# A change to a kernel

A Trainium2 kernel in Tile. Each change is traced through the code before it is run; then its result is given, and at the end why.

## The inputs

From the reference program:

~~~python
D_MODEL = 2048
BATCH = 1
SEQ = 512
DEPTH = 2
D_MIX = D_MODEL
CONV_W = D_MIX // 4
CONV_K = 3
SB_HEADS = 8
SB_HD = 128
SB_W = SB_HEADS * SB_HD
SB_BLOCK = 128
GLA_HEADS = 4
GLA_W = D_MIX - CONV_W - SB_W
GLA_DV = GLA_W // GLA_HEADS
GLA_DK = GLA_DV // 2
GLA_LR = 16
GLA_TAU = 16.0
GLA_CHUNK = 64
EPS = 1e-6
IN_SPLITS = (CONV_W,) * 4 + (SB_W,) * 4 + (GLA_HEADS * GLA_DK,) * 2 + (GLA_W,) * 2 + (GLA_LR,)
N_IN = sum(IN_SPLITS)
kernel_name = "hybrid_conv_stickbreak_gla_parallel"
_drawn_inputs = setup_inputs
def setup_inputs(seed: int = 0) -> dict:
    key = jax.random.key(seed)
    ks = jax.random.split(key, 12)
    f32 = jnp.float32
    n = lambda k, shape: jax.random.normal(k, shape, f32)
    x = n(ks[0], (BATCH, SEQ, D_MODEL))
    norm_g = 1.0 + 0.02 * n(ks[1], (DEPTH, D_MODEL))
    w_in = n(ks[2], (DEPTH, D_MODEL, N_IN)) * D_MODEL ** -0.5
    conv_w = n(ks[3], (DEPTH, CONV_K, CONV_W)) * CONV_K ** -0.5
    conv_b = 0.02 * n(ks[4], (DEPTH, CONV_W))
    sb_qn_g = 1.0 + 0.02 * n(ks[5], (DEPTH, SB_HD))
    sb_kn_g = 1.0 + 0.02 * n(ks[6], (DEPTH, SB_HD))
    gla_w_up = n(ks[7], (DEPTH, GLA_LR, GLA_HEADS * GLA_DK)) * GLA_LR ** -0.5
    gla_b_up = 0.02 * n(ks[8], (DEPTH, GLA_HEADS * GLA_DK))
    gla_on_g = 1.0 + 0.02 * n(ks[9], (DEPTH, GLA_DV))
    w_out = n(ks[10], (DEPTH, D_MIX, D_MODEL)) * (D_MIX ** -0.5) * 0.5
    return {"x": x, "norm_g": norm_g, "w_in": w_in, "conv_w": conv_w, "conv_b": conv_b,
            "sb_qn_g": sb_qn_g, "sb_kn_g": sb_kn_g, "gla_w_up": gla_w_up, "gla_b_up": gla_b_up,
            "gla_on_g": gla_on_g, "w_out": w_out}
def setup_inputs(seed=0):
    import zlib
    import numpy as np
    out = dict(_drawn_inputs(seed))
    spreads = {}
    factors = {'norm_g': 4.135,
     'conv_b': 26.472,
     'sb_qn_g': 35.278,
     'sb_kn_g': 35.661,
     'gla_b_up': 63.602,
     'gla_on_g': 64.0}
    for name, (base, spread) in spreads.items():
        noise = np.random.default_rng([zlib.crc32(name.encode()), seed]).standard_normal(out[name].shape)
        drawn = base * np.exp(spread * noise) if base else spread * noise
        out[name] = __import__('jax').numpy.asarray(drawn.astype(out[name].dtype))
    for name, factor in factors.items():
        out[name] = (out[name] * factor).astype(out[name].dtype)
    return out
~~~

## The kernel

This version passes the check below. Parts that the changes do not touch are left out, as marked.

~~~python
import concourse.bass as bass
import concourse.tile as tile
from concourse import bass_isa, mybir
from concourse._compat import with_exitstack
F32 = mybir.dt.float32
F16 = mybir.dt.float16
BF16 = mybir.dt.bfloat16
I32 = mybir.dt.int32
U8 = mybir.dt.uint8
AF = mybir.ActivationFunctionType
ALU = mybir.AluOpType
AX = mybir.AxisListType
LNEXP = "natural_log_exp_and_others"
PSUM = bass.MemoryType.PSUM
DRAM = bass.MemoryType.DRAM
P = 128
EPS = 1e-6
TAU = 16.0
XBITS = 7.0
RED = bass_isa.ReduceOp
MAGIC = 12582912.0
CV_H, CV_B, CV_C, CV_G = 0, 512, 1024, 1536
SB_Q, SB_K, SB_V, SB_G = 2048, 3072, 4096, 5120
GL_Q, GL_K, GL_V, GL_G, GL_LR = 6144, 6400, 6656, 7168, 7680
CHUNKS = ((((3, 0), (2, 512)), (3, 2)), (((0, 0), (1, 128)), (0, 1)))
SEVEN = {"gla": (), "conv0": (1,), "sb": (1,2), "conv1": (0,), "out": (2, 3, 4, 5, 6)}
@with_exitstack
def hybrid_trunk(ctx, tc, x, norm_g, w_in, conv_w, conv_b, sb_qn_g, sb_kn_g,
                 gla_w_up, gla_b_up, gla_on_g, w_out, out):
    nc = tc.nc
    V, S, G, T = nc.vector, nc.scalar, nc.gpsimd, nc.tensor
    depth, D = norm_g.shape
    seq = x.shape[1]
    KT = D // P
    NT = seq // P
    HK = KT // 2
    GW = 256
    LR = 16
    GX = GW + LR
    QK4 = HK // 2
    WT = QK4 * GX
    NG = D // GW
    const = ctx.enter_context(tc.tile_pool(name="const", bufs=1))
    stage = ctx.enter_context(tc.tile_pool(name="stage", bufs=4))
    wpool = ctx.enter_context(tc.tile_pool(name="wpool", bufs=6))
    big = ctx.enter_context(tc.tile_pool(name="big", bufs=2))
    work = ctx.enter_context(tc.tile_pool(name="work", bufs=2))
    small = ctx.enter_context(tc.tile_pool(name="small", bufs=2))
    psp = ctx.enter_context(tc.tile_pool(name="psp", bufs=3, space=PSUM))
    psz = ctx.enter_context(tc.tile_pool(name="psz", bufs=2, space=PSUM))
    psm = ctx.enter_context(tc.tile_pool(name="psm", bufs=1, space=PSUM))
    dram = ctx.enter_context(tc.tile_pool(name="dram", bufs=1, space=DRAM))
    uid = [0]
    def nm(s):
        uid[0] += 1
        return f"{s}_{uid[0]}"
    def sm(n, tag, bufs=None):
        return small.tile([P, n], F32, tag=tag, name=nm(tag), bufs=bufs)
    def wk(shape, tag, bufs=None, dt=F32):
        return work.tile(shape, dt, tag=tag, name=nm(tag), bufs=bufs)
    def newbig(tag, shape, dt):
        return big.tile(shape, dt, tag="big", name=nm(tag))
    def bank(pool, tag):
        return pool.tile([P, 512], F32, tag=tag, name=nm("ps" + tag))
    def bank2():
        return psz.tile([P, 2, 512], F32, tag="z", name=nm("psz"))
    S.preload_act_table_set(LNEXP)
    xin = x.rearrange("b s d -> (b s) d")
    xs = dram.tile([seq, D], F32, tag="xs", name="xs")
    mixd = dram.tile([KT, P, seq], F32, tag="mixd", name="mixd")
    xt = [newbig("x", [P, 2, D], F32) for _ in range(2)]
    def xload(t):
        nc.sync.dma_start(xt[t // 2][:, t % 2, :], xin[t * P:(t + 1) * P, :])
    grow = wk([4, D // 4], "e")
    nc.sync.dma_start(grow, norm_g[0].rearrange("(r c) -> r c", r=4))
    ngr = const.tile([P, depth, KT], F32, tag="ngr", name="ngr")
    S.dma_start(ngr, norm_g.rearrange("l (p k) -> p l k", k=KT))
    xload(0)
    order = tc.manual_schedule(engines={mybir.EngineType.DVE, mybir.EngineType.Activation})
    order.__enter__()
    ones = const.tile([P, 1], F32, tag="ones", name="ones")
    V.memset(ones, 1.0)
    epst = const.tile([P, 1], F32, tag="epst", name="epst")
    V.memset(epst, EPS)
    colno = wk([P, P], "th", 2)
    V.tensor_tensor_scan(colno, ones.to_broadcast([P, P]), ones.to_broadcast([P, P]), -1.0, ALU.mult, ALU.add)
    parno = wk([P, 32], "raw")
    V.transpose(parno, colno[:, :32])
    for q in range(1, 4):
        qs = slice(32 * q, 32 * q + 32)
        V.tensor_scalar(parno[qs], parno[qs], 32.0 * q, None, ALU.add)
    pno = parno[:, :1]
    ident = const.tile([P, P], F32, tag="ident", name="ident")
    V.tensor_scalar(ident, colno, pno, None, ALU.is_equal)
    LEV = [64, 32, 16, 8, 4, 2, 1, 0]
    masks = const.tile([P, len(LEV), P], U8, tag="masks", name="masks")
    def make_masks():
        bits = wk([P, 2, P], "e", dt=I32)
        V.tensor_copy(bits[:, 0, :], colno)
        V.tensor_copy(bits[:, 1, :], pno.to_broadcast([P, P]))
        V.tensor_tensor(bits[:, 0, :], bits[:, 0, :], bits[:, 1, :], ALU.bitwise_xor)
        far = bits[:, 1, :].bitcast(F32)
        V.tensor_copy(far, bits[:, 0, :])
        V.tensor_scalar(bits[:, 1, :], bits[:, 1, :], 0x7F800000, None, ALU.bitwise_and)
        for li, h in enumerate(LEV):
            V.tensor_scalar(masks[:, li, :], far, float(h), None, ALU.is_equal)
    avg = const.tile([P, 1], F32, tag="avg", name="avg")
    G.memset(avg, 1.0 / P)
    HT = P // 2
    def gains(l):
        gb = [wk([P, D // 2], "g") for _ in range(2)]
        for h in range(2):
            S.dma_start(gb[h], norm_g[l, h * (D // 2):(h + 1) * (D // 2)].partition_broadcast(P))
        return gb
    NP = depth * (12 + 4 + 1 + 1 + 2 + 1)
    prow = wk([NP, P], "e")
    base = {}
    rows = []
    r = 0
    for nm_, ap, n in (
        ("cw", conv_w.rearrange("l j (k c) -> (l j k) c", c=P), depth * 12),
        ("cb", conv_b.rearrange("l (k c) -> (l k) c", c=P), depth * 4),
# ... lines 123 to 130 left out
    par = const.tile([P, NP], F32, tag="par", name="par")
    def pcol(k, i):
        return par[:, base[k] + i:base[k] + i + 1]
    def allmax(src, n, tag):
        gm = sm(n, tag + "gm")
        G.partition_all_reduce(gm, src, P, RED.absmax)
        return gm
    def pow2(dst, m, lift, tag):
        c = sm(dst.shape[-1], tag + "pc")
        V.tensor_scalar(c, m, 2.0 ** -90, None, ALU.max)
        V.tensor_scalar(c.bitcast(I32), c.bitcast(I32), 0x7F800000, None, ALU.bitwise_and)
        V.tensor_scalar(dst, c, 2.0 ** lift, None, ALU.mult)
    def rsqrt(dst, src, scale, n, tag):
        r0 = sm(n, tag + "r0")
        S.activation(r0, src, AF.Ln, scale=scale, bias=epst)
        S.activation(r0, r0, AF.Exp, scale=-0.5)
        m = sm(n, tag + "rm")
        V.tensor_scalar(m, src, scale, EPS, ALU.mult, ALU.add)
        t = sm(n, tag + "rt")
        V.scalar_tensor_tensor(t, r0, -0.5, r0, ALU.mult, ALU.mult)
        V.tensor_tensor(t, t, m, ALU.mult)
        V.scalar_tensor_tensor(dst, t, 1.5, r0, ALU.add, ALU.mult)
    identb = const.tile([P, P], BF16, tag="identb", name="identb")
    V.tensor_copy(identb, ident)
    gb = []
    g3 = wk([4, 3, D // 4], "qp", 1, BF16)
    def gain_bits(i):
        S.activation(g3[:, i, :], grow, AF.Copy)
        if i < 2:
            V.tensor_tensor(grow, grow, g3[:, i, :], ALU.subtract)
    gps_ = [bank2(), bank2()]
    def spread(h):
        for a in range(2):
            r = 2 * h + a
            for i in range(3):
                T.matmul(gps_[h][:, a, :], identb[:4, r:r + 1].to_broadcast([4, P]), g3[:, i, :], start=i == 0,
                         stop=i == 2)
    def gain_copy(h):
        gb.append(wk([P, D // 2], "g"))
        S.activation(gb[h], gps_[h].rearrange("p a c -> p (a c)"), AF.Copy)
    xun = const.tile([P, depth], F32, tag="xun", name="xun")
    kg = const.tile([P, depth, P], F32, tag="kg", name="kg")
    zun = const.tile([P, depth], F32, tag="zun", name="zun")
    nzun = const.tile([P, depth], F32, tag="nzun", name="nzun")
    nbu = const.tile([P, depth, 2], F32, tag="nbu", name="nbu")
    onmax = const.tile([P, depth], F32, tag="onmax", name="onmax")
    gmx = sm(depth, "gmx")
    gain_bits(0)
    V.tensor_reduce(gmx, ngr, AX.X, ALU.max, apply_absolute_value=True)
    gps = bank(psm, "m")
    T.transpose(gps[:depth, :P], gmx, ident)
    gtop = sm(depth + 1, "gtop")
    gain_bits(1)
# ... lines 184 to 186 left out
    V.tensor_reduce(gtop[:depth, depth:], gps[:depth, :P], AX.X, ALU.max)
    V.tensor_scalar(gtop[:depth, :depth], ident[:depth, :depth], gtop[:depth, depth:], None, ALU.mult)
    T.matmul(gps[:, P:P + depth], ones[:depth].to_broadcast([depth, P]), gtop[:depth, :depth], start=True, stop=True)
    pow2(xun, gps[:, P:P + depth], -XBITS, "x")
    xsc = const.tile([P, depth], F32, tag="xsc", name="xsc")
    xub = const.tile([P, depth], F32, tag="xub", name="xub")
    V.tensor_scalar(xub, xun.bitcast(I32), 1.0, (50 - 127 - MAGIC) * 2.0 ** 23, ALU.mult, ALU.add)
    V.tensor_scalar(xsc.bitcast(I32), xun.bitcast(I32), -1.0, float(254 << 23), ALU.mult, ALU.add)
    negi = wk([P, P], "ga", dt=F16)
    V.tensor_scalar(negi, ident, -1.0, None, ALU.mult)
    cmask = const.tile([P, P], BF16, tag="cmask", name="cmask")
    V.tensor_scalar(cmask, colno, pno, -1e30, ALU.is_ge, ALU.mult)
    def layer_consts():
        pps = bank(psm, "m")
        T.transpose(pps[:, :NP], prow, ident[:NP, :NP])
        V.tensor_copy(par, pps[:, :NP])
        for l in range(depth):
            V.tensor_reduce(onmax[:, l:l + 1], pcol("on", l), AX.X, ALU.max, apply_absolute_value=True)
            V.tensor_scalar(onmax[:, l:l + 1], onmax[:, l:l + 1], float(P) ** 0.5, None, ALU.mult)
            gq = sm(2, "kg")
            V.scalar_tensor_tensor(gq[:, 0:1], pcol("qn", l), float(P) ** -0.5, pcol("kn", l), ALU.mult, ALU.mult)
            V.tensor_scalar(gq[:, 1:2], allmax(gq[:, 0:1], 1, "k"), 2.0 ** -20, None, ALU.max)
            pow2(zun[:, l:l + 1], gq[:, 1:2], -20.0, "k")
            V.tensor_scalar(nzun[:, l:l + 1], zun[:, l:l + 1], -1.0, None, ALU.mult)
            V.reciprocal(gq[:, 1:2], zun[:, l:l + 1])
            dg = wk([P, P], "e")
            V.tensor_scalar(gq[:, 0:1], gq[:, 0:1], gq[:, 1:2], 2.0 ** -10, ALU.mult, ALU.mult)
            V.tensor_scalar(dg, ident, gq[:, 0:1], None, ALU.mult)
            T.matmul(pps[:, (l + 1) * P:(l + 2) * P], ones.to_broadcast([P, P]), dg, start=True, stop=True)
            V.tensor_copy(kg[:, l, :], pps[:, (l + 1) * P:(l + 2) * P])
            V.tensor_scalar(nbu[:, l, :], par[:, base["bu"] + 2 * l:base["bu"] + 2 * l + 2], -1.0, None, ALU.mult)
    specs = []
    modes = []
    def plan(l, src, cols, seven):
        specs.append((l, src, cols))
        modes.append(seven)
    for l in range(depth):
        for n, cols in enumerate(([(GL_V, GW)], [(GL_V + GW, GW), (GL_LR, LR)], [(GL_Q, GW)], [(GL_K, GW)],
                                  [(GL_G, GW)], [(GL_G + GW, GW)])):
            plan(l, w_in, cols, n in SEVEN["gla"])
        for j in range(2):
            if j:
                for jj in range(4):
                    for n, c0 in ((2, SB_Q), (3, SB_K), (0, SB_V), (1, SB_G)):
                        plan(l, w_in, [(c0 + jj * GW, GW)], n in SEVEN["sb"])
            for n, c0 in enumerate((CV_H, CV_C, CV_G, CV_B)):
                plan(l, w_in, [(c0 + j * GW, GW)], n in SEVEN["conv1" if j else "conv0"])
        for gi in range(NG):
            plan(l, w_out, [(gi * GW, GW)], gi in SEVEN["out"])
    ratio = {}
    loaded = {}
    cursor = [0]
    def load(i):
        with tc.high_priority():
            load_(i)
    staged, peak, scales = {}, {}, {}
    def junk(n):
        return wk([P, HK * GW], "junk", 1, dt=U8)[:, :n]
    def fetch(i):
        l, src, cols = specs[i]
        staged[i] = st = []
        for h in range(2):
            s_ = stage.tile([P, HK, GW], F32, tag="st", name=nm("st"))
            c0 = cols[0][0]
            nc.sync.dma_start(
                s_, src[l, h * HK * P:(h + 1) * HK * P, c0:c0 + GW].rearrange("(k p) n -> p k n", p=P))
            st.append(s_)
        if len(cols) > 1:
            c0, w = cols[1]
            staged[i, 2] = s_ = wk([P, KT, LR], "ga")
            nc.sync.dma_start(s_, src[l, :, c0:c0 + w].rearrange("(k p) n -> p k n", p=P))
    def wmax(i, h):
        if h == 0:
            peak[i] = sm(2 + len(specs[i][2]) // 2, "wm")
        S.activation(junk(HK * GW).rearrange("p (k n) -> p k n", k=HK), staged[i][h], AF.Square,
                     accum_out=peak[i][:, h:h + 1])
        if h and len(specs[i][2]) > 1:
            S.activation(junk(KT * LR).rearrange("p (k n) -> p k n", k=KT), staged[i, 2], AF.Square,
                         accum_out=peak[i][:, 2:3])
    def wscale(i):
        l, src, cols = specs[i]
        m = sm(1, "wq")
        if i:
# ... lines 270 to 274 left out
            V.tensor_scalar(m, gm[:, 0:1], gm[:, 1:2], 2.0 ** -120, ALU.add, ALU.max)
        else:
            ps = bank(psm, "m")[:, :1]
            pk = peak.pop(i)
            for j, (a, b) in enumerate(((ones, pk[:, 0:1]), (ones, pk[:, 1:2]), (pk[:, 2:3], pk[:, 2:3]))):
                T.matmul(ps, a.to_broadcast([P, P]), b, start=j == 0, stop=j == 2)
            V.tensor_scalar(m, ps, 2.0 ** -120, None, ALU.max)
        V.tensor_scalar(m, m.bitcast(I32), 2.0 ** -24, MAGIC, ALU.mult, ALU.add)
        sc = sm(1, "ws")
        V.tensor_scalar(sc.bitcast(I32), m, -(2.0 ** 23), (MAGIC + 204) * 2.0 ** 23, ALU.mult, ALU.add)
        u = sm(1, "wu", bufs=6)
        V.tensor_scalar(u.bitcast(I32), m, 2.0 ** 23, ratio[l] if src is w_out else xub[:, l:l + 1],
                        ALU.mult, ALU.add)
        loaded[i] = ([], u)
        scales[i] = sc
    def wtile(i):
        w = wpool.tile([P, 2, WT], F16, tag="w", name=nm("w"))
        loaded[i][0].append(w)
        return w
    def wpeak0(part):
        if part == 0:
            peak[0] = sm(3, "wm0")
        if part < 2:
            ks = slice(0, HK) if part == 0 else slice(HK // 2, HK)
            n = (ks.stop - ks.start) * GW
            S.activation(junk(n).rearrange("p (k n) -> p k n", n=GW), staged[0][part][:, ks, :GW], AF.Square,
                         accum_out=peak[0][:, part:part + 1])
        else:
            V.tensor_reduce(peak[0][:, 2:3], staged[0][1][:, :HK // 2, :GW], AX.XY, ALU.max,
                            apply_absolute_value=True)
    def quarter(i, q, hl):
        n = sum(c[1] for c in specs[i][2])
        return loaded[i][0][q][:, hl, :QK4 * n].rearrange("p (k n) -> p k n", n=n)
    def staged4(i, q):
        return staged[i][q // 2][:, (q % 2) * QK4:(q % 2 + 1) * QK4, :]
    def whi0(h, q, eng):
        wtile(0)
        hi = quarter(0, 2 * h + q, 0)
        if eng is S:
            S.activation(hi, staged4(0, 2 * h + q), AF.Copy, scale=scales[0])
        else:
            V.tensor_scalar(hi, staged4(0, 2 * h + q), scales[0], None, ALU.mult)
    his = {}
    los = {}
    def whi(i, q):
        wtile(i)
        if len(specs[i][2]) > 1:
            S.activation(quarter(i, q, 0)[:, :, GW:], staged[i, 2][:, q * QK4:(q + 1) * QK4, :], AF.Copy,
                         scale=scales[i])
        his.setdefault(i, []).append(S.activation(quarter(i, q, 0)[:, :, :GW], staged4(i, q), AF.Copy, scale=scales[i]))
    def wlo(i, q):
        hi, lo = (quarter(i, q, h) for h in range(2))
        los[i] = V.scalar_tensor_tensor(lo[:, :, :GW], staged4(i, q), scales[i], hi[:, :, :GW], ALU.mult, ALU.subtract)
        if len(specs[i][2]) > 1:
            V.scalar_tensor_tensor(lo[:, :, GW:], staged[i, 2][:, q * QK4:(q + 1) * QK4, :], scales[i], hi[:, :, GW:],
                                   ALU.mult, ALU.subtract)
    def right(i):
        a, b = (staged[i][0][:, :, c * P:(c + 1) * P] for c in range(2))
        c, d = (staged[i][1][:, :, c * P:(c + 1) * P] for c in range(2))
        def part(x):
            w = wtile(i)
            hi, lo = (w[:, h, :HK * P].rearrange("p (k n) -> p k n", n=P) for h in range(2))
            his.setdefault(i, []).append(S.activation(hi, x, AF.Copy, scale=scales[i]))
            V.scalar_tensor_tensor(lo, x, scales[i], hi, ALU.mult, ALU.subtract)
# ... lines 339 to 349 left out
    def load_(i):
        with tc.issue_after(his[i - 1][min(1, len(his[i - 1]) - 1)].ins):
            for h in range(2):
                wmax(i, h)
        wscale(i)
        if modes[i]:
            right(i)
            return
        for q in range(4):
            whi(i, q)
            wlo(i, q)
    def weights():
        i = cursor[0]
        cursor[0] += 1
        if i + 2 < len(specs):
            with tc.high_priority():
                fetch(i + 2)
        if i and i + 1 < len(specs):
            load(i + 1)
        return loaded.pop(i)
# ... lines 370 to 377 left out
    def xnorm(l, t):
        tot = ssq[:, t, 0:1]
        if l:
            tot = sm(1, "xtot")
            V.tensor_reduce(tot, ssq[:, t, :], AX.X, ALU.add)
        rstd = sm(1, "xrstd")
        rsqrt(rstd, tot, 1.0 / D, 1, "x")
        rs_ = sm(1, "xrs")
        V.tensor_tensor(rs_, rstd, xsc[:, l:l + 1], ALU.mult)
        xscale[t] = rs_
    def xgain(t, h):
        xv = xt[t // 2][:, t % 2, h * (D // 2):(h + 1) * (D // 2)]
        V.scalar_tensor_tensor(xv, xv, xscale[t], gb[h], ALU.mult, ALU.mult)
    xps = {}
    def xhigh(t, h, dst):
        xv = xt[t // 2][:, t % 2, :]
        xps[t, h] = ps = bank2().rearrange("p a (k c) -> p (a k) c", c=P)
        for i in range(HK):
            k = h * HK + i
            T.matmul(ps[:, i, :], xv[:, k * P:(k + 1) * P], ident, start=i % 4 == 0, stop=True, is_transpose=True,
                     skip_group_check=True)
        S.activation(dst[0][:, h * HK:(h + 1) * HK, t, :], ps, AF.Copy)
    def xlow(t, h, dst, on_pe):
        ps = xps.pop((t, h))
        xh, xl = (a[:, h * HK:(h + 1) * HK, t, :] for a in dst)
        if not on_pe:
            V.tensor_tensor(xl, ps, xh, ALU.subtract)
            return
        for i in range(0, HK, 4):
            T.matmul(ps[:, i:i + 4, :], negi, xh[:, i:i + 4, :], start=False, stop=True, skip_group_check=True)
        S.activation(xl, ps, AF.Copy)
# ... lines 409 to 422 left out
    mix = [const.tile([P, KT, NT, P], F16, tag=f"act{i}", name=f"act{i}") for i in range(2)]
    def xsquare(t):
        S.activation(junk(D), xt[t // 2][:, t % 2, :], AF.Square, accum_out=ssq[:, t, 0:1])
# ... lines 426 to 483 left out
    def wview(w, hl, k, n):
        return w[k // QK4][:, hl, (k % QK4) * n:(k % QK4 + 1) * n]
    def project_cols():
        w, u = weights()
        ps = [bank(psp, "p") for _ in range(2)]
# ... lines 489 to 502 left out
        ps = [bank(psp, "p") for _ in range(2)]
# ... lines 504 to 514 left out
    def project_by_token(n):
        w, u = weights()
        for t in range(NT):
            o = bank(psp, "p")
            for i, (a_, part) in enumerate(((xh, 0), (xl, 0), (xh, 1))):
                for k in range(KT):
                    T.matmul(o[:, :n], a_[:, k, t, :], wview(w, part, k, n),
                             start=i == 0 and k == 0, stop=i == 2 and k == KT - 1)
            yield t, o, u
    def quarters(sums):
        def own(th, kh):
            return [a[:, kh * HK:(kh + 1) * HK, 2 * th:2 * th + 2, :] for a in mix]
        return own(0, 0), sums[1], own(0, 1), sums[0], sums[2], sums[3], own(1, 1)
# ... lines 528 to 543 left out
        def tmp(tag):
            return wk([P, 2 * P], tag, 1)
# ... lines 546 to 570 left out
    class Raw:
        unit = 1.0
        def __init__(self, dst):
            self.dst = dst
        def add(self, o, ps, s):
            V.tensor_tensor(o, ps, s, ALU.add)
        def sub(self, o, ps, s):
            V.tensor_tensor(o, ps, s, ALU.subtract)
        def first(self, ps):
            with tc.high_priority():
                S.activation(self.dst(0, 0), self.like(ps), AF.Copy)
        def last4(self, vv, ps):
            with tc.high_priority():
                V.tensor_tensor(self.dst(1, 1), self.like(vv), self.like(ps), ALU.subtract)
        def plus(self, r, c, ps, s):
            with tc.high_priority():
                V.tensor_tensor(self.dst(r, c), self.like(ps), self.like(s), ALU.add)
        def like(self, a):
            return a
    def cols7(sums, dst):
        def at(r, c):
            return dst[:, c, r * 2 * P:(r + 1) * 2 * P]
        return seven(quarters(sums), True, lambda u: Raw(at))
    class RawToks(Raw):
        def like(self, a):
            return a.rearrange("p (t c) -> p t c", c=P)
    def toks7(sums, dst):
        def at(r, c):
            return dst[:, 2 * r:2 * r + 2, c * P:(c + 1) * P]
        return seven(quarters(sums), False, lambda u: RawToks(at))
    def column_sums(pieces):
        tt = V.tensor_tensor
        for x11, x12, x21, x22 in pieces:
            tt(x22, x21, x22, ALU.subtract)
            tt(x21, x11, x21, ALU.subtract)
            tt(x11, x22, x11, ALU.subtract)
            tt(x12, x12, x11, ALU.add)
    def x_sums():
        for t in range(2):
            column_sums([(xt[0][:, t, :D // 2], xt[0][:, t, D // 2:], xt[1][:, t, :D // 2], xt[1][:, t, D // 2:])])
        where = ((1, 1), (0, 0), (1, 0), (0, 1))
        tags = iter((("g", 2), ("g", 2), ("zw", 1), ("raw", 2), ("qT", 2), ("qp", 1), ("th", 2), ("th", 2)))
        parts = {}
        for i in (0, 2, 1, 3):
            th, kh = where[i]
            for t in range(2):
                v = xt[th][:, t, kh * (D // 2):(kh + 1) * (D // 2)]
                parts[i, t] = a = wk([P, 2, D // 2], *next(tags), F16)
                S.activation(a[:, 0], v, AF.Copy)
                V.tensor_tensor(a[:, 1], v, a[:, 0], ALU.subtract)
        sums = {}
        for pair in ((0, 2), (1, 3)):
            b = newbig("s", [P, 2, 2, HK, 2, P], F16)
            for n, i in enumerate(pair):
                sums[i] = [b[:, n, hl] for hl in range(2)]
                for t in range(2):
                    for hl in range(2):
                        nc.sync.dma_start_transpose(sums[i][hl][:, :, t, :], parts[i, t][:, hl])
        return sums
    for l in range(depth):
        last = l == depth - 1
        m32 = None
        def cols(dst):
            if modes[cursor[0]]:
                u = cols7(sums, dst)
                return [dst[:, c, :] for c in range(2)], u
            return project_cols()
        def toks(tag, bufs):
            if modes[cursor[0]]:
                raw = wk([P, NT, GW], tag, bufs)
                u = toks7(sums, raw)
                return [raw[:, 2 * b:2 * b + 2, :].rearrange("p t c -> p (t c)") for b in range(2)], u, raw
            return *project_toks(), None
        def gate(mx=None):
            g = wk([P, 2, seq], "g")
            ps, u = cols(g)
            nu = sm(1, "nu")
            S.activation(nu, u, AF.Copy, scale=-1.0)
            for c in range(2):
                a = wk([P, seq], "ga")
                S.activation(a, ps[c], AF.Exp, scale=nu)
                V.tensor_scalar(a, a, 2.0 ** 62, None, ALU.min)
                S.activation(a, a, AF.Ln, bias=1.0)
                S.activation(a, a, AF.Exp, scale=-1.0)
                V.scalar_tensor_tensor(g[:, c, :], ps[c], u, a, ALU.mult, ALU.mult)
            if mx is not None:
                V.tensor_reduce(mx, g, AX.XY, ALU.max, apply_absolute_value=True)
            return g
        pmix = sm(8, "pmix")
        def mixscale(j, m, tag):
            pow2(pmix[:, j:j + 1], m, -12.0, tag)
        def spill(k, y):
            nc.sync.dma_start(mixd[k], y)
        gv = [wk([P, 2, NT, GW], "v", dt=F16) for _ in range(2)]
        gu = sm(2, "gu")
        def split_v(v, t, o):
            S.activation(v[:, 0, t, :], o, AF.Copy, scale=2.0 ** -14)
            V.scalar_tensor_tensor(v[:, 1, t, :], o, 2.0 ** -14, v[:, 0, t, :], ALU.mult, ALU.subtract)
        for t, o, u in project_by_token(GW):
            split_v(gv[0], t, o[:, :GW])
        if l == 0:
            layer_consts()
        V.tensor_scalar(gu[:, 0:1], u, 2.0 ** 35, None, ALU.mult)
        tp = bank(psm, "m")
        for t, o, u in project_by_token(GX):
            split_v(gv[1], t, o[:, :GW])
            lr = sm(LR, "lr")
            V.tensor_scalar(lr, o[:, GW:GX], u, None, ALU.mult)
            T.transpose(tp[:LR, t * P:(t + 1) * P], lr, ident)
        V.tensor_scalar(gu[:, 1:2], u, 2.0 ** 35, None, ALU.mult)
        wup = wk([LR, 2 * P], "ga")
        nc.sync.dma_start(wup, gla_w_up[l])
        lrT = wk([LR, seq], "e")
        V.tensor_copy(lrT, tp[:LR, :])
        Pc = wk([P, 2, seq], "raw")
        for p in range(2):
            gp = bank(psm, "m")
            T.matmul(gp, wup[:, p * P:(p + 1) * P], lrT, start=True, stop=True)
            bcol = par[:, base["bu"] + 2 * l + p:base["bu"] + 2 * l + p + 1]
            a = wk([P, seq], "ga")
            S.activation(a, gp, AF.Abs, bias=bcol)
            S.activation(a, a, AF.Exp, scale=-1.0)
            S.activation(a, a, AF.Ln, bias=1.0)
            r_ = wk([P, seq], "za")
            S.activation(r_, gp, AF.Relu, bias=nbu[:, l, p:p + 1], scale=-1.0)
            V.tensor_tensor(a, a, r_, ALU.add)
            for t in range(NT):
                ts_ = slice(t * P, (t + 1) * P)
                V.tensor_tensor_scan(Pc[:, p, ts_], ones.to_broadcast([P, P]), a[:, ts_], 0.0, ALU.mult, ALU.add)
        sums = None
        if any(modes[cursor[0]:cursor[0] + 30]):
            with tc.issue_after(los[cursor[0] - 1].ins):
                sums = x_sums()
        src_, tgt_ = (wk([P, 2, 2, seq], "th", 2, F16) for _ in range(2))
        att_ = wk([P, 2, 2 * seq], "qp", 1, F16)
        src16 = [[src_[:, b, i] for i in range(2)] for b in range(2)]
        tgt16 = [[tgt_[:, b, i].rearrange("p (t h c) -> p t h c", t=NT, h=2) for i in range(2)] for b in range(2)]
        att16 = [att_[:, i].rearrange("p (t h c) -> p t h c", t=NT, h=2) for i in range(2)]
        for a in src_, tgt_:
            G.memset(a, 0.0)
        nT = sm(2 * NT, "nT").rearrange("p (a t) -> p a t", a=2)
        V.tensor_scalar(nT, Pc.rearrange("p a (t c) -> p a t c", c=P)[:, :, :, P - 1], -1.0 / TAU, None, ALU.mult)
# ... lines 713 to 716 left out
        for tag in ("qT", "kT"):
            o = wk([P, 2, seq], tag)
            ps, u = cols(o)
            mx = sm(2, tag + "mx")
# ... lines 721 to 729 left out
            for c in range(2):
                S.activation(o[:, c, :], ps[c], AF.Copy, scale=s_)
            qk.append(o)
            un = sm(1, tag + "un")
# ... lines 734 to 746 left out
        def split_src(e, dst, b):
            hi, lo = (dst(a) for a in src16[b])
            S.activation(hi, e, AF.Copy)
            V.tensor_tensor(lo, e, hi, ALU.subtract)
        def split_tgt(e, b):
            for hh in range(2):
                hs = slice(hh * HT, (hh + 1) * HT)
                eh = e[hs].rearrange("p (g c) -> p g c", c=HT)
                hi, lo = (a[hs, :, hh, :] for a in tgt16[b])
                S.activation(hi, eh, AF.Copy)
                V.tensor_tensor(lo, eh, hi, ALU.subtract)
        def mm3(o, sb, ss, tb, g0, g1):
            for i, (a, b) in enumerate(((0, 0), (0, 1), (1, 0))):
                T.matmul(o, src16[sb][a][:, ss], tgt16[tb][b][:, g0:g1].rearrange("p g h c -> p (g h c)"),
                         start=i == 0, stop=i == 2)
        tsl = [slice(t * P, (t + 1) * P) for t in range(NT)]
        for p in range(2):
            Pp, q_, k_ = Pc[:, p, :], gq[:, p, :], gk[:, p, :]
            attd = wk([P, NT, 2, P], *(("zw", 1), ("raw", 2))[p])
            G.memset(attd, 0.0)
            for li, h in enumerate(LEV[:-1]):
                b = li % 2
                e = wk([P, 2, seq // 2], "e")
                def sides(a):
                    a4 = a.rearrange("p (b s j) -> p b s j", s=2, j=h)
                    return a4[:, :, 0, :], a4[:, :, 1, :]
                (P0, P1), (k0, _), (_, q1) = sides(Pp), sides(k_), sides(q_)
                e0, e1 = (e[:, i, :].rearrange("p (b j) -> p b j", j=h) for i in range(2))
                if h > 1:
                    ref = P0[:, :, h - 1:h].to_broadcast([P, seq // (2 * h), h])
                    V.tensor_tensor(e0, P0, ref, ALU.subtract)
                    V.tensor_tensor(e1, ref, P1, ALU.subtract)
                    S.activation(e, e, AF.Exp, scale=1.0 / TAU)
                    V.scalar_tensor_tensor(e0, e0, 1.0, k0, ALU.min, ALU.mult)
                    split_src(e0, lambda a: sides(a)[0], b)
                else:
                    V.tensor_tensor(e1, P0, P1, ALU.subtract)
                    S.activation(e[:, 1, :], e[:, 1, :], AF.Exp, scale=1.0 / TAU)
                    split_src(k_, lambda a: a, b)
                V.scalar_tensor_tensor(e1, e1, 1.0, q1, ALU.min, ALU.mult)
                split_tgt(e[:, 1, :], b)
                aps = bank2()[:, 0, :]
# ... lines 789 to 859 left out
                V.scalar_tensor_tensor(o_, r_, pcol("on", l), gg[p][:, hh, :], ALU.mult, ALU.mult)
                spill(12 + 2 * p + hh, o_)
        def mix_unit():
            pmx = allmax(pmix, 8, "r")
            V.tensor_reduce(pmx[:, 0:1], pmx, AX.X, ALU.max)
            ratio[l] = sm(1, "rub")
            V.tensor_scalar(ratio[l], pmx[:, 0:1].bitcast(I32), 1.0, (50 - 127 - MAGIC) * 2.0 ** 23, ALU.mult, ALU.add)
            rp = sm(1, "rpm")
            V.reciprocal(rp, pmx[:, 0:1])
            return rp
        def mix_load():
            m = [newbig("m", [P, HK, seq], F32) for _ in range(2)]
            for k0 in (0, 4, 8, 12):
                for k in range(k0, k0 + 4):
                    if k not in (2, 3, 10, 11):
                        nc.sync.dma_start(m[k // HK][:, k % HK, :], mixd[k])
            return m
        def mix_split(k, s_):
            y = m32[k // HK][:, k % HK:k % HK + 2, :]
            hi, lo = (a[:, k:k + 2].rearrange("p k t c -> p k (t c)") for a in mix)
            S.activation(hi, y, AF.Copy, scale=s_)
            V.scalar_tensor_tensor(lo, y, s_, hi, ALU.mult, ALU.subtract)
# ... lines 882 to 897 left out
        def conv_in(j, then=lambda: None, last_=lambda: None):
# ... lines 899 to 904 left out
            then()
            y = wk([P, 2, seq], "kT")
            ps, u = cols(y)
            uu = sm(1, "uu")
# ... lines 909 to 911 left out
            for c in range(2):
                ch = 2 * j + c
                def w_(i):
                    return pcol("cw", (l * 3 + i) * 4 + ch)
                V.tensor_scalar(y[:, c, :], hb[:, c, :], w_(2), pcol("cb", l * 4 + ch), ALU.mult, ALU.add)
                for d in (1, 2):
                    V.scalar_tensor_tensor(y[:, c, d:], hb[:, c, :seq - d], w_(2 - d), y[:, c, d:], ALU.mult, ALU.add)
            last_()
            return y
        def conv_out(j, y, then=lambda: None):
# ... lines 922 to 924 left out
            def limit(m):
                V.tensor_reduce(m, y, AX.XY, ALU.max, apply_absolute_value=True)
                return m
            then()
            s_ = None
            if j:
                V.tensor_scalar(bound[:, 1:2], limit(bound[:, 0:1]), loaded[cursor[0]][1], 2.0 ** 28, ALU.mult, ALU.mult)
                mixscale(j, bound[:, 1:2], "c")
                s_ = mix_unit()
            ps, u = cols(None if j else wk([P, 2, seq], "qT"))
            for c in range(2):
                V.scalar_tensor_tensor(m32[0][:, 2 + c, :] if j else y[:, c, :], ps[c], u, y[:, c, :], ALU.mult, ALU.mult)
            if not j:
                mixscale(j, limit(bound[:, 0:1]), "c")
# ... lines 939 to 942 left out
        later = []
        def go():
            if later:
                later.pop(0)()
        def attend(j, qT, kT, vh, vl, vu, g):
            th = [None, None]
            def scores(hh):
                th[hh] = wk([P, 2, 10, P], "th", 2, F16)
                for n, (qtiles, _) in enumerate(CHUNKS):
                    zw = sum((t + 1) * P for t, _ in qtiles)
                    z = bank2().rearrange("p a c -> p (a c)")
                    for t, o in qtiles:
                        for i, (a_, b_) in enumerate(((0, 0), (0, 1), (1, 0))):
                            T.matmul(z[:, o:o + (t + 1) * P], qT[:, a_, t, hh, :], kT[:, b_, :t + 1, hh, :],
                                     start=i == 0 and o % 512 == 0, stop=False, skip_group_check=True)
                        T.matmul(z[:, o + t * P:o + (t + 1) * P], identb, cmask, start=False, stop=True,
                                 skip_group_check=True)
                    a = wk([P, 896], "za")
                    parts = a.bitcast(F16)
                    a = a[:, :zw]
                    zs = zun[:, l:l + 1]
                    S.activation(a, z[:, :zw], AF.Abs, scale=zs)
                    S.activation(a, a, AF.Exp, scale=-1.0)
                    S.activation(a, a, AF.Ln, bias=1.0)
                    w = wk([P, zw], "zw", 1)
                    S.activation(w, z[:, :zw], AF.Relu, scale=zs)
                    for t, o in qtiles:
                        grow_, keep_ = (x[:, o:o + (t + 1) * P][:, ::-1] for x in (w, a))
                        V.tensor_tensor_scan(keep_, grow_, keep_, 0.0, ALU.add, ALU.add)
                    V.scalar_tensor_tensor(w, z[:, :zw], zs, a, ALU.mult, ALU.subtract)
                    S.activation(w, w, AF.Exp)
                    wh, wl = parts[:, :zw], parts[:, 896:896 + zw]
                    S.activation(wh, w, AF.Copy, scale=2.0 ** 14)
                    V.scalar_tensor_tensor(wl, w, 2.0 ** 14, wh, ALU.mult, ALU.subtract)
                    for i, part in enumerate((wh, wl)):
                        nc.sync.dma_start_transpose(th[hh][:, i, 7 * n:7 * n + zw // P, :], part)
            def values(hh):
                hs = slice(hh * P, (hh + 1) * P)
                op = bank(psm, "m").rearrange("p (t c) -> p t c", c=P)
                k = 4 + 2 * j + hh
                y = wk([P, NT, P], "e") if m32 is None else \
                    m32[k // HK][:, k % HK, :].rearrange("p (t c) -> p t c", c=P)
                for n, (qtiles, cols) in enumerate(CHUNKS):
                    at = {t: 7 * n + o // P for t, o in qtiles}
                    top, q0 = max(at), min(at)
                    for kt in range(top + 1):
                        ts_ = [t for t in cols if t >= kt]
                        first = at[ts_[0]] + kt
                        step = at[cols[1]] - at[cols[0]]
                        c0 = 2 * n + cols.index(ts_[0])
                        for i, (a_, b_) in enumerate(((vh, 0), (vh, 1), (vl, 0))):
                            T.matmul(op[:, c0:c0 + len(ts_), :], a_[:, kt, hs],
                                     th[hh][:, b_, first:first + (len(ts_) - 1) * step + 1:step, :],
                                     start=n == i == kt == 0, stop=n == 1 and i == 2 and kt == top,
                                     skip_group_check=True)
                for n, (_, cols) in enumerate(CHUNKS):
                    q0 = min(cols)
                    a = op[:, 2 * n:2 * n + 2, :]
                    V.scalar_tensor_tensor(y[:, q0:q0 + 2, :], a[:, ::-1, :] if cols[0] > cols[1] else a, vu,
                                           g[:, hh, q0 * P:(q0 + 2) * P].rearrange("p (t c) -> p t c", c=P),
                                           ALU.mult, ALU.mult)
                if m32 is None:
                    spill(k, y.rearrange("p t c -> p (t c)"))
            later.extend((lambda: scores(0), lambda: scores(1), lambda: values(0), lambda: values(1)))
        for j in range(4):
            bm = sm(2, "bm")
            qkT = []
            for gain in (None, kg[:, l, :]):
                ps, u, raw = toks("raw", 2)
                sq = sm(8, "qs")
                made = raw is not None
                raw = raw if made else wk([P, NT, GW], "raw")
                for b in range(2):
                    rb = raw[:, 2 * b:2 * b + 2, :]
                    if not made:
                        S.activation(rb, ps[b].rearrange("p (a c) -> p a c", a=2), AF.Copy)
                    e = wk([P, 2 * GW], "e")
                    S.activation(e, rb.rearrange("p a c -> p (a c)"), AF.Square)
                    V.tensor_reduce(sq[:, 4 * b:4 * b + 4], e.rearrange("p (a c) -> p a c", c=P), AX.X, ALU.add)
                u2 = sm(1, "qu2")
                V.tensor_scalar(u2, u, u, 1.0 / P, ALU.mult, ALU.mult)
                rs = sm(8, "qr")
                rsqrt(rs, sq, u2, 8, "q")
                V.tensor_scalar(rs, rs, u, None, ALU.mult)
                if gain is None:
                    r8 = raw.rearrange("p a (h c) -> p (a h) c", c=P)
                    V.tensor_tensor(r8, r8, rs.rearrange("p (a o) -> p a o", o=1).to_broadcast([P, 8, P]), ALU.mult)
                else:
                    for t in range(NT):
                        for hh in range(2):
                            rp = raw[:, t, hh * P:(hh + 1) * P]
                            V.scalar_tensor_tensor(rp, rp, rs[:, 2 * t + hh:2 * t + hh + 1], gain, ALU.mult, ALU.mult)
                top = 2.0 ** 10 if gain is None else 1.0
                parts = wk([P, 2, NT * GW], "qp", 1, F16)
                S.activation(parts[:, 0], raw.rearrange("p t c -> p (t c)"), AF.Copy, scale=top)
                V.scalar_tensor_tensor(parts[:, 1], raw.rearrange("p t c -> p (t c)"), top, parts[:, 0],
                                       ALU.mult, ALU.subtract)
                nT_ = wk([P, 2, NT, 2, P], "kT" if qkT else "qT", dt=F16)
                for i in range(2):
                    nc.sync.dma_start_transpose(nT_[:, i].rearrange("p t h c -> p (t h) c"), parts[:, i])
                qkT.append(nT_)
                go()
            ps, u, _ = toks("raw", 2)
            vhl = wk([P, 2, NT, GW], "v", dt=F16)
            vh, vl = vhl[:, 0], vhl[:, 1]
            for b in range(2):
                bs = slice(2 * b, 2 * b + 2)
                v3 = ps[b].rearrange("p (a c) -> p a c", a=2)
                S.activation(vh[:, bs, :], v3, AF.Copy, scale=2.0 ** -14)
                V.scalar_tensor_tensor(vl[:, bs, :], v3, 2.0 ** -14, vh[:, bs, :], ALU.mult, ALU.subtract)
            vu = sm(1, "vu")
            S.activation(vu, u, AF.Copy)
            go()
            g = gate(bm[:, 1:2])
            m = sm(1, "sbm")
            V.tensor_scalar(m, bm[:, 1:2], vu, 2.0 ** 28, ALU.mult, ALU.mult)
            mixscale(2 + j, m, "b")
            attend(j, *qkT, vh, vl, vu, g)
            go()
        def load_mix():
            nonlocal m32
            m32 = mix_load()
            go()
        y = conv_in(1, go, load_mix)
        s_ = conv_out(1, y, go)
        while later:
            go()
        LATE = (10, 11, 2, 3)
        for k in (0, 4, 6, 8, 12, 14, 10, 2):
            mix_split(k, s_)
        if any(modes[cursor[0]:cursor[0] + NG]):
            sums = mix_sums(s_)
        if not last:
            xt = [newbig("x", [P, 2, D], F32) for _ in range(2)]
            ssq = sm(NT * NG, "ssq").rearrange("p (t g) -> p t g", g=NG)
            gb = gains(l + 1)
        res_src = xin if l == 0 else xs
        def land(gi, dst, t, n, c0, w, ot):
            to = out[0] if last else xs
            nc.sync.dma_start(to[t * P:(t + n) * P, c0:c0 + w].rearrange("(t p) c -> p t c", p=P), dst)
            if not last:
                if ot is not None:
                    nc.sync.dma_start(xt[t // 2][:, t % 2:t % 2 + n, c0:c0 + w], dst)
        def square(gi, t, dst):
            S.activation(junk(GW), dst, AF.Square, accum_out=ssq[:, t, gi:gi + 1])
        def place(gi, t, n, c0, w, ot):
            if ot is not None:
                o = c0 - gi * GW
                return ot[:, t:t + n, o:o + w]
            return xt[t // 2][:, t % 2:t % 2 + n, c0:c0 + w]
        def finish(gi, t, n, ps, u, rt, ot):
            dst = place(gi, t, n, gi * GW, GW, ot)
            V.scalar_tensor_tensor(dst, ps.rearrange("p (a c) -> p a c", c=GW)[:, :n, :], u, rt[:, t:t + n, :],
                                   ALU.mult, ALU.add)
            land(gi, dst, t, n, gi * GW, GW, ot)
            if not last:
                for i in range(n):
                    square(gi, t + i, dst[:, i, :])
        class Residual:
            def __init__(self, gi, u, rt, ot):
                self.gi, self.unit, self.rt, self.ot = gi, u, rt, ot
            def at(self, r, c):
                return (place(self.gi, 2 * r, 2, self.gi * GW + c * P, P, self.ot),
                        self.rt[:, 2 * r:2 * r + 2, c * P:(c + 1) * P])
            def like(self, a):
                return a.rearrange("p (t c) -> p t c", c=P)
            def add(self, o, ps, s):
                V.scalar_tensor_tensor(o, ps, self.unit, s, ALU.mult, ALU.add)
            def sub(self, o, ps, s):
                V.scalar_tensor_tensor(o, ps, self.unit, s, ALU.mult, ALU.subtract)
            def first(self, ps):
                dst, r = self.at(0, 0)
                with tc.high_priority():
                    V.scalar_tensor_tensor(dst, self.like(ps), self.unit, r, ALU.mult, ALU.add)
            def last4(self, vv, ps):
                self.nu = sm(1, "nu")
                S.activation(self.nu, self.unit, AF.Copy, scale=-1.0)
                dst, r = self.at(1, 1)
                V.tensor_tensor(r, self.like(vv), r, ALU.add)
                with tc.high_priority():
                    V.scalar_tensor_tensor(dst, self.like(ps), self.nu, r, ALU.mult, ALU.add)
            def plus(self, r_, c, ps, s):
                dst, r = self.at(r_, c)
                V.tensor_tensor(r, self.like(s), r, ALU.add)
                with tc.high_priority():
                    V.scalar_tensor_tensor(dst, self.like(ps), self.unit, r, ALU.mult, ALU.add)
        for gi in range(NG):
            rt = wk([P, NT, GW], "qT")
            S.dma_start(rt, res_src[:, gi * GW:(gi + 1) * GW].rearrange("(t p) c -> p t c", p=P))
            ot = wk([P, NT, GW], "kT") if last or gi < 2 else None
            if modes[cursor[0]]:
                seven(quarters(sums), False, lambda u: Residual(gi, u, rt, ot))
# ... lines 1135 to 1140 left out
            elif gi == NG - 1:
                for t, o, u in project_by_token(GW):
                    finish(gi, t, 1, o[:, :GW], u, rt, ot)
                    if not last:
                        with tc.high_priority():
                            xprep(l + 1, t, mix)
            else:
                ps, u = project_toks(LATE if gi < 2 else ())
                for b in range(2):
                    finish(gi, 2 * b, 2, ps[b], u, rt, ot)
_INS = ["x", "norm_g", "w_in", "conv_w", "conv_b", "sb_qn_g", "sb_kn_g",
        "gla_w_up", "gla_b_up", "gla_on_g", "w_out"]
_OUTS = [((1, 512, 2048), "float32")]
def kernel(**inputs):
# ... lines 1155 to 1161 left out
    for name in _INS:
        a = _np.ascontiguousarray(inputs[name])
        arrays[f"in_{name}_dram"] = a
        args.append(nc.dram_tensor(f"in_{name}_dram", a.shape, _mybir.dt.from_np(a.dtype), kind="ExternalInput").ap())
    for i, (shape, dtype) in enumerate(_OUTS):
        dt = _mybir.dt.from_np(_np.dtype(dtype))
        args.append(nc.dram_tensor(f"out_{i}_dram", shape, dt, kind="ExternalOutput").ap())
# ... lines 1169 to 1174 left out
~~~

## The check

Each version is built for the chip and then run in the instruction-level simulator with its race detector on. The run must end, and the outputs must be finite and agree with the reference within bounds. A version can fail by a data race, a semaphore race, a deadlock, NaN or inf, wrong values, a read of memory that it has not written, or a refusal by the build. The simulator fills memory that was never written with NaN and refuses most reads of bytes that still belong to an earlier tile. Tile gives a tile its slot at its first write; tiles of one tag take their slots in the order in which the code first writes them, while other ready work may be reordered; a deadlock over slots is found when the kernel is built. The race detector takes semaphore waits and drains, with what follows from them, as order. Queue order serves between TensorE's matmuls and transposes, except in the row-tile case below; on another engine it does not order a compute instruction's write after an earlier compute instruction's read, whatever the distance. It also counts as data races, when nothing orders them, two engines on one PSUM bank and 32-partition quadrant, reads included; two matmuls from different row tiles of one tiling mode into one bank and quadrant; and two Pool instructions in which different Q7 cores both read or both write the same 16 partitions, the cores being counted from each operand's start partition. A wait on an engine's compute instruction covers its earlier compute instructions. Most reads of SBUF or PSUM bytes last written under another tensor's name are refused, padding included.

## Change 1, to the kernel above

~~~diff
--- before.py
+++ after.py
@@ -22,8 +22,9 @@
 CV_H, CV_B, CV_C, CV_G = 0, 512, 1024, 1536
 SB_Q, SB_K, SB_V, SB_G = 2048, 3072, 4096, 5120
 GL_Q, GL_K, GL_V, GL_G, GL_LR = 6144, 6400, 6656, 7168, 7680
+ORDER = (((0, SB_V), (2, SB_Q), (3, SB_K), (1, SB_G)), ((2, SB_Q), (3, SB_K), (0, SB_V), (1, SB_G)))
 CHUNKS = ((((3, 0), (2, 512)), (3, 2)), (((0, 0), (1, 128)), (0, 1)))
-SEVEN = {"gla": (), "conv0": (1,), "sb": (1,2), "conv1": (0,), "out": (2, 3, 4, 5, 6)}
+SEVEN = {"gla": (), "conv0": (0, 1, 2, 3), "sb": (0, 1), "conv1": (), "out": (2, 3, 4, 5, 6)}
 @with_exitstack
 def hybrid_trunk(ctx, tc, x, norm_g, w_in, conv_w, conv_b, sb_qn_g, sb_kn_g,
                  gla_w_up, gla_b_up, gla_on_g, w_out, out):
@@ -94,7 +95,14 @@
     V.tensor_scalar(ident, colno, pno, None, ALU.is_equal)
     LEV = [64, 32, 16, 8, 4, 2, 1, 0]
     masks = const.tile([P, len(LEV), P], U8, tag="masks", name="masks")
+    pick = const.tile([P, 3], F32, tag="pick", name="pick")
     def make_masks():
+        V.memset(pick, 0.0)
+        for i in range(3):
+            V.memset(pick[32 * i:32 * i + 32, i:i + 1], 1.0)
+        end = slice(96, 128)
+        V.tensor_scalar(pick[end, 1:2], pno[end], 112.0, None, ALU.is_ge)
+        V.tensor_scalar(pick[end, 0:1], pno[end], 112.0, None, ALU.is_lt)
         bits = wk([P, 2, P], "e", dt=I32)
         V.tensor_copy(bits[:, 0, :], colno)
         V.tensor_copy(bits[:, 1, :], pno.to_broadcast([P, P]))
@@ -227,7 +235,7 @@
         for j in range(2):
             if j:
                 for jj in range(4):
-                    for n, c0 in ((2, SB_Q), (3, SB_K), (0, SB_V), (1, SB_G)):
+                    for n, c0 in ORDER[min(jj, 1)]:
                         plan(l, w_in, [(c0 + jj * GW, GW)], n in SEVEN["sb"])
             for n, c0 in enumerate((CV_H, CV_C, CV_G, CV_B)):
                 plan(l, w_in, [(c0 + j * GW, GW)], n in SEVEN["conv1" if j else "conv0"])
@@ -671,21 +679,40 @@
         if l == 0:
             layer_consts()
         V.tensor_scalar(gu[:, 0:1], u, 2.0 ** 35, None, ALU.mult)
-        tp = bank(psm, "m")
+        wup = wk([P, 2 * P], "ga")
+        nc.sync.dma_start(wup, gla_w_up[l].rearrange("(o r) c -> o r c", o=1).to_broadcast([P // LR, LR, 2 * P]))
+        lr = sm(NT * LR, "lr").rearrange("p (t r) -> p t r", r=LR)
         for t, o, u in project_by_token(GX):
             split_v(gv[1], t, o[:, :GW])
-            lr = sm(LR, "lr")
-            V.tensor_scalar(lr, o[:, GW:GX], u, None, ALU.mult)
-            T.transpose(tp[:LR, t * P:(t + 1) * P], lr, ident)
+            V.tensor_scalar(lr[:, t], o[:, GW:GX], u, None, ALU.mult)
         V.tensor_scalar(gu[:, 1:2], u, 2.0 ** 35, None, ALU.mult)
-        wup = wk([LR, 2 * P], "ga")
-        nc.sync.dma_start(wup, gla_w_up[l])
-        lrT = wk([LR, seq], "e")
-        V.tensor_copy(lrT, tp[:LR, :])
+        part = wk([P, 2 * P], "e", dt=BF16)
+        wst = wk([P, 2 * P], "za", dt=BF16)
+        for i in range(3):
+            S.activation(part, wup, AF.Copy)
+            if i == 0:
+                V.tensor_scalar(wst, part, pick[:, 0:1], None, ALU.mult)
+            else:
+                V.scalar_tensor_tensor(wst, part, pick[:, i:i + 1], wst, ALU.mult, ALU.add)
+            if i < 2:
+                V.tensor_tensor(wup, wup, part, ALU.subtract)
+        stack = wk([P, NT, P // LR, LR], "e", dt=BF16)
+        for i, bs in enumerate((slice(0, 6, 2), slice(1, 6, 2), slice(6, 8))):
+            n = 3 if i < 2 else 2
+            S.activation(stack[:, :, bs, :], lr.rearrange("p t (o r) -> p t o r", o=1).to_broadcast([P, NT, n, LR]),
+                         AF.Copy)
+            if i < 2:
+                V.tensor_tensor(lr, lr, stack[:, :, i, :], ALU.subtract)
+        tp = bank(psm, "m")
+        for t in range(NT):
+            T.matmul(tp[:, t * P:(t + 1) * P], stack[:, t].rearrange("p b r -> p (b r)"), identb, start=t == 0,
+                     stop=t == NT - 1, skip_group_check=True)
+        lrT = wk([P, seq], "za", dt=BF16)
+        S.activation(lrT, tp, AF.Copy)
         Pc = wk([P, 2, seq], "raw")
         for p in range(2):
             gp = bank(psm, "m")
-            T.matmul(gp, wup[:, p * P:(p + 1) * P], lrT, start=True, stop=True)
+            T.matmul(gp, wst[:, p * P:(p + 1) * P], lrT, start=True, stop=True)
             bcol = par[:, base["bu"] + 2 * l + p:base["bu"] + 2 * l + p + 1]
             a = wk([P, seq], "ga")
             S.activation(a, gp, AF.Abs, bias=bcol)
@@ -1004,8 +1031,23 @@
                 if m32 is None:
                     spill(k, y.rearrange("p t c -> p (t c)"))
             later.extend((lambda: scores(0), lambda: scores(1), lambda: values(0), lambda: values(1)))
+        def value_group():
+            ps, u, _ = toks("raw", 2)
+            vhl = wk([P, 2, NT, GW], "v", dt=F16)
+            vh, vl = vhl[:, 0], vhl[:, 1]
+            for b in range(2):
+                bs = slice(2 * b, 2 * b + 2)
+                v3 = ps[b].rearrange("p (a c) -> p a c", a=2)
+                S.activation(vh[:, bs, :], v3, AF.Copy, scale=2.0 ** -14)
+                V.scalar_tensor_tensor(vl[:, bs, :], v3, 2.0 ** -14, vh[:, bs, :], ALU.mult, ALU.subtract)
+            vu = sm(1, "vu")
+            S.activation(vu, u, AF.Copy)
+            go()
+            return vh, vl, vu
         for j in range(4):
             bm = sm(2, "bm")
+            if j == 0:
+                vh, vl, vu = value_group()
             qkT = []
             for gain in (None, kg[:, l, :]):
                 ps, u, raw = toks("raw", 2)
@@ -1042,17 +1084,8 @@
                     nc.sync.dma_start_transpose(nT_[:, i].rearrange("p t h c -> p (t h) c"), parts[:, i])
                 qkT.append(nT_)
                 go()
-            ps, u, _ = toks("raw", 2)
-            vhl = wk([P, 2, NT, GW], "v", dt=F16)
-            vh, vl = vhl[:, 0], vhl[:, 1]
-            for b in range(2):
-                bs = slice(2 * b, 2 * b + 2)
-                v3 = ps[b].rearrange("p (a c) -> p a c", a=2)
-                S.activation(vh[:, bs, :], v3, AF.Copy, scale=2.0 ** -14)
-                V.scalar_tensor_tensor(vl[:, bs, :], v3, 2.0 ** -14, vh[:, bs, :], ALU.mult, ALU.subtract)
-            vu = sm(1, "vu")
-            S.activation(vu, u, AF.Copy)
-            go()
+            if j:
+                vh, vl, vu = value_group()
             g = gate(bm[:, 1:2])
             m = sm(1, "sbm")
             V.tensor_scalar(m, bm[:, 1:2], vu, 2.0 ** 28, ALU.mult, ALU.mult)
~~~

### Trace

1. The hunks, in order.
 - Constants: new `ORDER` puts V before Q and K for `jj == 0`. `SEVEN` becomes conv0 all four, sb (0, 1), conv1 none.
 - `pick`: const tile [128, 3] F32, filled in `make_masks` by VectorE from `pno`.
 - `plan`: walks `ORDER[min(jj, 1)]`.
 - GLA gate projection: `wup` grows to [128, 256] (tag "ga") and is loaded by a broadcast DMA before the token loop. `lr` is one [128, 4, 16] tile. New tiles are `part` ("e"), `wst` ("za"), `stack` ("e") and `lrT` (now "za", BF16). `tp` (psm "m") now comes after the token loop. The gate matmul reads `wst` and `lrT`.
 - `value_group`: the V block becomes a function, called first for j = 0 and in the old place for j > 0.

2. Does the consumption order match `ORDER`? For j = 0 the specs are V, Q, K, G, and the code calls `value_group()`, then the two `toks`, then `gate`. For j = 1, 2, 3 both sides run Q, K, V, G. The numbers n also stay with their columns: 0 for V and 1 for G. `modes[cursor[0]]` therefore meets the right group, and `cols`/`toks` choose the seven path from it. `sums` is made before all of these whenever any of the next 30 modes is true, and conv0 makes that so. The bodies of `seven`, `right`, `conv_in` and `conv_out` are left out or partly so. In the printed part of `conv_out`, for j = 1, `cols(None ...)` needs plain mode, and conv1 is now empty, so that holds.

3. Is `pick` right, and are its operands legal? `colno` scans 0..127 and `parno` holds the partition number after the `32.0 * q` additions. The memsets start at partitions 0, 32 and 64. The comparisons start at 96 on both sides. Partitions 96–111 get column 0, partitions 112–127 get column 1, and the rest of that quadrant is 0. All of it is on VectorE under one tile name, and Tile orders it. The call site of `make_masks` is in left-out lines. `bits` in the same function reads `pno` too, so the new read sits beside an existing one.

4. Does the stacked product give the wanted sum? `stack` blocks 0, 2, 4 hold the first BF16 piece of `lr`, blocks 1, 3, 5 the second, and blocks 6, 7 the third. The residue uses `stack[:, :, i, :]`, which is block 0 at i = 0 and block 1 at i = 1, so it subtracts the right piece. Transposed through `identb`, block b sits on partitions 16b..16b+15. `wst` holds piece 0 on 0–31, piece 1 on 32–63, piece 2 on 64–95, piece 0 on 96–111 and piece 1 on 112–127. That gives eight of the nine products, lacking only third times third. All 512 columns and all 128 rows are written. At t = 0 `start` clears the bank's bits, and later t write disjoint columns whose bits are clear, so they overwrite, as the Trainium skill's PSUM page says. The arithmetic closes.

5. Is the broadcast DMA well formed? The source is [8, 16, 256] with a zero step over 8 and the destination is [128, 256]. Both hold 32768 elements in the same order, and a repeated source is allowed. Whether the builder accepts differing ranks is not shown. It stays a small open risk.

6. Do the slots of "ga" and "e" suffice? In "ga", `negi`, `staged[1, 2]` and `wup` follow in that order at l = 0. `wup` needs `negi` finished, and its readers lie in `xlow`, which precedes the projections. `a` at p = 0 takes the slot of `staged[1, 2]` or `wup`, and both are done before the gate matmul. In "e", `part` and `stack` hold two slots. `part` ends at the third combination, and `stack` ends at the transposing matmuls. Neither waits on anything later.

7. Do the slots of "za" suffice? `wk` passes `bufs=None`, so the tag has the `work` pool's 2 slots. The first writes in code order are `wst`, `lrT`, then inside the loop `r_ = wk([P, seq], "za")` for p = 0 and again for p = 1. Earlier the same loop had only `r_` here, with `wup` in "ga" and `lrT` in "e". Now `wst` takes one slot and `lrT` the other. Who reads them last? The line `T.matmul(gp, wst[:, p * P:(p + 1) * P], lrT, start=True, stop=True)` reads both at p = 0 and again at p = 1. Neither slot can be released until the p = 1 matmul is done.

8. Can the p = 1 matmul run before `r_` of p = 0 is written? Its output is `gp = bank(psm, "m")`, from a pool with `bufs=1`. The eight banks are 3 in psp, 4 in psz and 1 in psm, so tag "m" has a single slot. The new `gp` needs the old one released. The old `gp` is read by `S.activation(a, gp, AF.Abs, bias=bcol)` and by `S.activation(r_, gp, AF.Relu, bias=nbu[:, l, p:p + 1], scale=-1.0)`. The second read is the very instruction that first writes `r_`.

9. The trip by hand at l = 0:
 - `tp` is copied into `lrT` and frees "m".
 - p = 0: the matmul fills `gp`; Abs, Exp and Ln run in "ga".
 - Relu into `r_` needs a "za" slot, and both are held, by `wst` and `lrT`.
 - They are released after the p = 1 matmul, which needs "m".
 - "m" is released after that same Relu.
 
 The cycle is Relu(p = 0) → release of `wst` or `lrT` → matmul(p = 1) → release of `gp`(p = 0) → Relu(p = 0).
 Could reordering break it? The matmul needs the bank and the Relu needs the slot, and no other instruction frees either. Being of smaller dtype does not help either, since a slot is sized to the tag's largest tile and holds one tile.

10. Remaining place: `value_group`. `vhl` uses tag "v" with two slots; for j = 0 it needs a `gv` tile finished, which the GLA section consumes earlier. `vu` is copied before use. `go()` at j = 0 finds `later` empty there. Nothing further is found.

11. Weighing: the slot cycle over "za" and the single psm bank is met in the first layer, on every schedule, and is closed by printed lines alone. The DMA rank question in step 5 is only possible, and would turn up as a refusal instead. The forecast is a deadlock over slots, found when the kernel is built.

Verdict before the run: it deadlocks (chance of passing: 3 in 100).

### Result

The version deadlocked.

~~~text
DeadlockException: Deadlock detected!
Tile th_139_1028 (needed by I-1031, InstMemset from kernel.py::737) is waiting for a slot of tag 'th' of pool 'work' (bufs=2); all of that tag's slots are held by th_135_1004, th_136_1007.
Tile psm_126_965 (needed by I-966, InstMatmult from kernel.py::715) is waiting for a slot of tag 'm' of pool 'psm' (bufs=1); all of that tag's slots are held by psm_123_952.
Tile za_125_958 (needed by I-959, InstActivation from kernel.py::722) is waiting for a slot of tag 'za' of pool 'work' (bufs=2); all of that tag's slots are held by za_118_929, za_121_949.
Tile s_138_1019 (needed by I-1020, InstDmaTransposeAnt from kernel.py::636) is waiting for a slot of tag 'big' of pool 'big' (bufs=2); all of that tag's slots are held by s_137_1010, x_2_88.
Tile st_303_2344 (needed by I-2345, InstDMACopy from kernel.py::259) is waiting for a slot of tag 'st' of pool 'stage' (bufs=4); all of that tag's slots are held by st_193_1336, st_194_1338, st_215_1487, st_216_1489.
Tile w_226_1513 (needed by I-1514, InstActivation from kernel.py::345) is waiting for a slot of tag 'w' of pool 'wpool' (bufs=6); all of that tag's slots are held by w_202_1354, w_203_1357, w_204_1360, w_205_1363, w_224_1505, w_225_1510.
Tile psp_232_1531 (needed by I-1556, InstMatmult from kernel.py::505) is waiting for a slot of tag 'p' of pool 'psp' (bufs=3); all of that tag's slots are held by psp_206_1366, psp_207_1367, psp_231_1530.
If the tiles on a line above must be live at the same time, raise bufs= for their tag or give some of them another tag.
  line 1202, in kernel: with _tile.TileContext(nc, schedule_with_timeline_sim=True) as tc:
~~~

## Trying a fix

Steps 7 to 9 found it: za_125_958 is the p = 0 `r_`, za_118_929 is `wst`, za_121_949 is `lrT`, and psm_126_965 is the p = 1 `gp` behind psm_123_952. Returning `lrT` to tag "e" leaves "za" one slot for `r_`; `part` is dead by then.

~~~diff
--- before.py
+++ after.py
@@ -708,5 +708,5 @@
             T.matmul(tp[:, t * P:(t + 1) * P], stack[:, t].rearrange("p b r -> p (b r)"), identb, start=t == 0,
                      stop=t == NT - 1, skip_group_check=True)
-        lrT = wk([P, seq], "za", dt=BF16)
+        lrT = wk([P, seq], "e", dt=BF16)
         S.activation(lrT, tp, AF.Copy)
         Pc = wk([P, 2, seq], "raw")
~~~

`r_` of p = 0 takes the free "za" slot, its Relu releases `gp`, and the p = 1 matmul then frees `wst` for the second `r_`. In "e", `lrT` follows `part` and `stack` and needs only one of them finished. No space is added. The other waits likely follow from this cycle. Open risks are the broadcast DMA's shape and the numbers, or a slot fault in left-out lines. Chance of passing: 83 in 100.

The patched version passed the check.

The run confirms the cause: with only `lrT` in tag "e" the build ends and the check passes, so the other waits in the message followed from this cycle. The new `SEVEN` and the broadcast DMA passed in the same run; the patched version was not run on a chip. The patch cures the fault for the check and keeps the rest of the change. Moving `wst` out of "za" would be another place, if a slot is free there.

## Why change 1 failed

The rule comes from the message and the code: a slot frees only after its tile's last access, here its last reader. An operand that a loop reads on every trip therefore holds its slot until the last trip's read, and the loop's own tile of the same tag needs a slot beside it if that last read waits for the tile's writer. Before the change `wup` in "ga" and `lrT` in "e" left "za" to `r_` at this place, so the Relu could always be placed and the bank freed.

On a chip. The build stops while the instructions are being ordered, so no program exists and nothing reaches a chip.

The trace in hindsight. Steps 7 to 9 decided it, and they hold: two "za" slots held through the p = 1 matmul, one "m" bank, and a Relu that is both the last reader of `gp` and the first writer of `r_`.

The recount holds: 3 + 4 + 1 = 8 banks, 8 · 16 · 256 = 128 · 256 = 32768, eight of nine products. The broadcast DMA doubt of step 5 is settled by the run: the patched version keeps that line, builds and passes. Step 2 leaned on left-out bodies, step 3 on an unseen call of `make_masks`, and step 10 on left-out lines for where `gv` is consumed; the patched version keeps all of these parts and passes, though no run tested them one by one.

To carry over. When a loop operand moves to another tag, count the tiles of that tag still live until the loop's last trip against its `bufs`, including the loop's own tile. Then check whether that tile's first writer is also the last reader of a one-slot PSUM tile that the next trip needs.
